# A change to a kernel

A Trainium2 kernel in raw Bass for eight cores. Each change is traced through the code before it is run; then its result is given, and at the end why.

## The inputs

From the reference program:

~~~python
D_MODEL = 1024
BATCH = 8
SEQ = 4096
DEPTH = 2
HEAD_DIM = 64
ATTN_GROUPS = ((128, 1), (512, 4), (2048, 16))
HEADS_PER_GROUP = 4
N_ATTN_HEADS = HEADS_PER_GROUP * len(ATTN_GROUPS)
ATTN_WIDTH = N_ATTN_HEADS * HEAD_DIM
ATTN_OUT_WIDTH = HEADS_PER_GROUP * HEAD_DIM
ROT_DIM = HEAD_DIM // 4
ROPE_THETA = 500000.0
POOL_WINDOWS = (2, 4, 8, 16)
POOL_WIDTH = D_MODEL // 2
POOL_GROUP = POOL_WIDTH // len(POOL_WINDOWS)
N_BRANCH = 2
IN_WIDTH = 3 * ATTN_WIDTH + POOL_WIDTH + N_BRANCH * D_MODEL
D_FF = (8 * D_MODEL // 3 + 127) // 128 * 128
CONV_WIDTH = 3
PLE_DIM = 256
DN_ALPHA = (2.0 * DEPTH) ** 0.25
DN_BETA = (8.0 * DEPTH) ** -0.25
LN_EPS = 1e-5
NEG_INF = -1e30
def setup_inputs(seed: int = 0) -> dict:
    key = jax.random.key(seed)
    ks = iter(jax.random.split(key, 32))
    def nrm(shape, scale):
        return jax.random.normal(next(ks), shape, jnp.float32) * scale
    return {
        "x": nrm((BATCH, SEQ, D_MODEL), 1.0),
        "p": nrm((DEPTH, BATCH, SEQ, PLE_DIM), 1.0),
        "ln0_g": 1.0 + nrm((D_MODEL,), 0.02),
        "ln0_b": nrm((D_MODEL,), 0.02),
        "w_in": nrm((DEPTH, D_MODEL, IN_WIDTH), D_MODEL ** -0.5),
        "w_attn_out": nrm((DEPTH, ATTN_OUT_WIDTH, D_MODEL), ATTN_OUT_WIDTH ** -0.5),
        "w_pool": nrm((DEPTH, len(POOL_WINDOWS), POOL_GROUP, POOL_GROUP), POOL_GROUP ** -0.5),
        "pool_scale": 1.0 + nrm((DEPTH, POOL_WIDTH), 0.02),
        "w_pool_out": nrm((DEPTH, POOL_WIDTH, D_MODEL), POOL_WIDTH ** -0.5),
        "w_o": nrm((DEPTH, D_MODEL, D_MODEL), DN_BETA * D_MODEL ** -0.5),
        "ln1_g": 1.0 + nrm((DEPTH, D_MODEL), 0.02),
        "ln1_b": nrm((DEPTH, D_MODEL), 0.02),
        "w_up": nrm((DEPTH, D_MODEL, 2 * D_FF), D_MODEL ** -0.5),
        "conv_w": nrm((DEPTH, CONV_WIDTH, 2 * D_FF), CONV_WIDTH ** -0.5),
        "conv_b": nrm((DEPTH, 2 * D_FF), 0.02),
        "w_down": nrm((DEPTH, D_FF, D_MODEL), DN_BETA * D_FF ** -0.5),
        "w_ple": nrm((DEPTH, PLE_DIM, D_MODEL), PLE_DIM ** -0.5),
        "w_ple_gate": nrm((DEPTH, D_MODEL, D_MODEL), D_MODEL ** -0.5),
        "ln2_g": 1.0 + nrm((DEPTH, D_MODEL), 0.02),
        "ln2_b": nrm((DEPTH, D_MODEL), 0.02),
    }
~~~

## The kernel

This version passes the check below. Parts that the changes do not touch are left out, as marked.

~~~python
import math
from contextlib import ExitStack
import numpy as np
import concourse.bass as bass
import concourse.mybir as mybir
from concourse.bass_utils import run_bass_kernel_spmd
F32 = mybir.dt.float32
BF16 = mybir.dt.bfloat16
AF = mybir.ActivationFunctionType
ALU = mybir.AluOpType
S = 4096
D = 1024
KC = 8
TB = 512
NB = S // TB
L = 2
IN_W = 4864
DFF = 2816
NFF = 22
PLE = 256
ALPHA = (2.0 * L) ** 0.25
EPS = 1e-5
DIL = (1, 4, 16)
ROPE_THETA = 500000.0
COMPUTE = ("pe", "act", "dve", "pool")
class _Rec:
    def __getattr__(self, name):
        def f(*a, **k):
            return (name, a, k)
        return f
class Sched:
    NDMA = 24
    def __init__(self, nc, es):
        self.nc = nc
        self.engs = ("pe", "act", "dve", "pool", "sp")
        self.ops = {e: [] for e in self.engs}
        self.cnt = {e: 0 for e in COMPUTE}
        self.sem = {e: es.enter_context(nc.semaphore("c_" + e)) for e in COMPUTE}
        self.nd = {"sp": self.NDMA, "pool": 2, "act": 12}
        self.dsem = {q: [es.enter_context(nc.semaphore("d_%s%d" % (q, i))) for i in range(self.nd[q])]
                     for q in ("sp", "pool", "act")}
        self.ndma = {"sp": 0, "pool": 0, "act": 0}
        self.waited = {e: {} for e in self.engs}
# ... lines 44 to 47 left out
    def _deps(self, eng, reads, writes):
        toks = []
# ... lines 50 to 71 left out
        return list(need.values())
    def _record(self, tok, reads, writes):
        for k in reads:
            lst = self.readers.setdefault(k, [])
# ... lines 76 to 80 left out
    def op(self, eng, fn, reads=(), writes=()):
        waits = self._deps(eng, reads, writes)
        self.cnt[eng] += 1
        tok = (self.sem[eng], self.cnt[eng], eng)
        self.ops[eng].append((waits, fn(_Rec()), self.sem[eng], 1))
        self._record(tok, reads, writes)
    def dma(self, q, out, in_, reads=(), writes=()):
        i = self.ndma[q]
        self.ndma[q] += 1
        sem = self.dsem[q][i % self.nd[q]]
        prev = 16 * (i // self.nd[q])
        val = prev + 16
        waits = self._deps(q, reads, writes)
        if prev > 0 and self.waited[q].get(id(sem), 0) < prev:
            waits.append((sem, prev))
            self.waited[q][id(sem)] = prev
        tok = (sem, val, "dma")
        self.ops[q].append((waits, ("dma_start", (), dict(out=out, in_=in_)), sem, 16))
        self._record(tok, reads, writes)
        self.all_dma_tokens.append(tok)
        return tok
    def barrier(self):
        toks = [(self.sem[e], self.cnt[e], "bar") for e in COMPUTE if self.cnt[e] > 0]
        latest = {}
        pool_sems = set(id(x) for x in self.dsem["pool"])
        for t in self.all_dma_tokens:
            if id(t[0]) in pool_sems:
                continue
            latest[id(t[0])] = t
        toks.extend((t[0], t[1], "bar") for t in latest.values())
        for e in self.engs:
            self.pending[e].extend(toks)
        self.lastw = {k: v for k, v in self.lastw.items() if isinstance(k, tuple) and k[0] == "wb"}
        self.readers = {}
    def final_wait(self, tokens):
        self.pending["sp"].extend(tokens)
        self.ops["sp"].append((self._deps("sp", (), ()), None, None, 0))
    def emit(self, block):
        def runner(e):
            def f(eng):
                for (waits, fn, sem, inc) in self.ops[e]:
                    for (s_, v_) in waits:
                        eng.wait_ge(s_, v_)
                    if fn is not None:
                        getattr(eng, fn[0])(*fn[1], **fn[2]).then_inc(sem, inc)
            return f
# ... lines 127 to 131 left out
WEIGHTS = [
# ... lines 133 to 136 left out
def build_program(n_layers=L, dump=False, stop=None):
    nc = bass.Bass("TRN2", target_bir_lowering=False)
    es = ExitStack()
    with es:
        def din(name, shape, dt=F32):
            return nc.dram_tensor(name, list(shape), dt, kind="ExternalInput").ap()
        xT = din("xT", [D, S])
        pT = din("pT", [L, PLE, S])
        wf = {n: din(n, [L * k * c // 1024, 1024]) for (n, k, c) in WEIGHTS}
        wb = {n: nc.dram_tensor(n + "_b", [L, k, c], BF16, kind="Internal").ap() for (n, k, c) in WEIGHTS}
# ... lines 147 to 155 left out
        yT = nc.dram_tensor("yT", [D, S], F32, kind="ExternalOutput").ap()
        hA = nc.dram_tensor("hA", [D, S], F32, kind="Internal").ap()
        hB = nc.dram_tensor("hB", [D, S], F32, kind="Internal").ap()
        hAb = nc.dram_tensor("hAb", [D, S], BF16, kind="Internal").ap()
        hBb = nc.dram_tensor("hBb", [D, S], BF16, kind="Internal").ap()
        dbg = {}
        if dump:
            for nm in ("d_h0", "d_h1", "d_h2"):
                dbg[nm] = nc.dram_tensor(nm, [D, S], F32, kind="ExternalOutput").ap()
            dbg["d_o"] = nc.dram_tensor("d_o", [128, 2 * S], F32, kind="ExternalOutput").ap()
        def fm(ap):
            return ap.rearrange("(k p) t -> p k t", p=128)
        sc = Sched(nc, es)
        ucount = [0]
        def uname(n):
            ucount[0] += 1
            return "%s_u%d" % (n, ucount[0])
        def sb(name, shape, dt=F32):
            return es.enter_context(nc.sbuf_tensor(name, list(shape), dt))
        ones_f = sb("ones_f", [128, 128])
# ... lines 176 to 181 left out
        lnv = sb("lnv_s", [128, 2 + 4 * L, KC])
        psc = sb("psc_s", [128, L, 4])
        cw = sb("cw_s", [128, L, 4, 2 * NFF])
        icnt = sb("icnt_s", [128, 2, 4, 8])
        banks = [es.enter_context(nc.psum_tensor("bank%d" % i, [128, 512], F32)) for i in range(7)]
        bankT = es.enter_context(nc.psum_tensor("bankT", [128, 1024], BF16))
        B8 = banks + [bankT.bitcast(F32)]
# ... lines 189 to 207 left out
        def issue_late_cast():
            if late_casts:
                a_ = late_casts.pop(0)
                sc.dma("pool", a_[0], a_[1], writes=[a_[2]])
        def issue_early_cast(after):
            if early_casts:
                a_ = early_casts.pop(0)
                sc.dma("pool", a_[0], a_[1], reads=after, writes=[a_[2]])
# ... lines 216 to 223 left out
        sc.op("dve", lambda e: e.tensor_copy(out=mask_b[:].rearrange("p a b -> p (a b)"), in_=mask_f[:]),
              reads=["mask_f"], writes=["mask_b"])
        def ln_acc(r, rkey, kc, tmp, eng="pool"):
            sq, acs, acq = tmp["sq"], tmp["acs"], tmp["acq"]
            j = kc % 2
            if kc == 0:
                sc.op("act", lambda e: e.activation(out=acq[:], in_=r[:, kc, :], func=AF.Square), reads=[(rkey, kc)], writes=["acq"])
                if eng == "pool":
                    sc.op("pool", lambda e: e.tensor_copy(out=acs[:], in_=r[:, kc, :]), reads=[(rkey, kc)], writes=["acs"])
                else:
                    sc.op("act", lambda e: e.activation(out=acs[:], in_=r[:, kc, :], func=AF.Copy), reads=[(rkey, kc)], writes=["acs"])
            else:
                sc.op("act", lambda e: e.activation(out=sq[:, j, :], in_=r[:, kc, :], func=AF.Square), reads=[(rkey, kc)], writes=[("sq", j)])
                sc.op(eng, lambda e: e.tensor_tensor(out=acs[:], in0=acs[:], in1=r[:, kc, :], op=ALU.add), reads=[(rkey, kc), "acs"], writes=["acs"])
                sc.op(eng, lambda e: e.tensor_tensor(out=acq[:], in0=acq[:], in1=sq[:, j, :], op=ALU.add), reads=[("sq", j), "acq"], writes=["acq"])
        def ln_stats(r, rkey, tmp):
            mean, var, acs, acq = tmp["mean"], tmp["var"], tmp["acs"], tmp["acq"]
            b_sum, b_sq = banks[5], banks[6]
# ... lines 242 to 254 left out
            sc.op("dve", lambda e: e.scalar_tensor_tensor(out=mean[:], in0=mean[:], scalar=-1.0, in1=var[:],
                                                          op0=ALU.mult, op1=ALU.mult),
                  reads=["mean", "var"], writes=["mean"])
        def ln_apply_steps(r, rkey, gi, bi, outs, outs_b, tmp, on_done=None, cast_eng="pool"):
            mean, var, yb = tmp["mean"], tmp["var"], tmp.get("yb")
            def chunk(kc):
                kk = (rkey, kc)
                sc.op("dve", lambda e: e.tensor_tensor(out=r[:, kc, :], in0=r[:, kc, :], in1=var[:], op=ALU.mult),
                      reads=[kk, "var"], writes=[kk])
                sc.op("dve", lambda e: e.tensor_tensor(out=r[:, kc, :], in0=r[:, kc, :], in1=mean[:], op=ALU.add),
                      reads=[kk, "mean"], writes=[kk])
                sc.op("act", lambda e: e.activation(out=r[:, kc, :], in_=r[:, kc, :], func=AF.Identity,
                                                    bias=lnv[:, bi, kc:kc + 1], scale=lnv[:, gi, kc:kc + 1]),
                      reads=[kk, "lnv"], writes=[kk])
                if outs_b:
                    if cast_eng == "act":
                        sc.op("act", lambda e: e.activation(out=yb[:, kc, :], in_=r[:, kc, :], func=AF.Copy), reads=[kk], writes=[("yb", kc)])
                    else:
                        sc.op(cast_eng, lambda e: e.tensor_copy(out=yb[:, kc, :], in_=r[:, kc, :]), reads=[kk], writes=[("yb", kc)])
            def fin():
                toks = []
                allk = [(rkey, kc) for kc in range(KC)]
                for (dap, dkey) in outs:
                    toks.append(sc.dma("act", dap, r[:], reads=allk, writes=[dkey]))
                for (dap, dkey) in outs_b:
                    sc.dma("act", dap, yb[:], reads=[("yb", kc) for kc in range(KC)], writes=[dkey])
                if on_done is not None:
                    on_done(toks)
            return [(lambda kc=kc: chunk(kc)) for kc in range(KC)] + [fin]
        final_tokens = []
        with ExitStack() as ph:
            def psb(name, shape, dt=F32):
                return ph.enter_context(nc.sbuf_tensor(uname(name), list(shape), dt))
# ... lines 288 to 301 left out
                for st_ in ln_apply_steps(r, rk, 0, 1, outs, [(fm(hAb)[:, :, bs], ("hAb", b))], tmp,
                                          on_done=(lambda toks: final_tokens.append(toks[-1])) if dump else None, cast_eng="act"):
                    st_()
            sc.barrier()
        for l in range(n_layers):
            g1, b1, g2, b2 = 2 + 4 * l, 3 + 4 * l, 4 + 4 * l, 5 + 4 * l
            lay = ExitStack()
            oT_all = lay.enter_context(nc.sbuf_tensor("oT_all%d" % l, [128, 2, S], BF16))
            with ExitStack() as ph:
                def psb(name, shape, dt=F32):
                    return ph.enter_context(nc.sbuf_tensor(uname(name), list(shape), dt))
                QT = [psb("QT%d" % g, [128, S], BF16) for g in range(3)]
                KT = [psb("KT%d" % g, [128, S], BF16) for g in range(3)]
                VT = [psb("VT%d" % g, [128, S], BF16) for g in range(3)]
# ... lines 316 to 491 left out
            with ExitStack() as ph:
                def psb(name, shape, dt=F32):
                    return ph.enter_context(nc.sbuf_tensor(uname(name), list(shape), dt))
# ... lines 495 to 518 left out
                nring = [0]
                def wload(wname, c0, width=512):
                    s_ = nring[0] % 6
                    nring[0] += 1
                    view = wb[wname][l].rearrange("(k p) n -> p k n", p=128)
                    sc.dma("sp", wr[:, s_, :, 0:width], view[:, :, c0:c0 + width], reads=[("wb", wname, l)], writes=[("wr", s_)])
                    return s_
                def load_block(b):
                    sl = b % 2
                    sc.dma("act", hb2[:, sl], fm(hAb)[:, :, b * TB:(b + 1) * TB], reads=[("hAb", b)], writes=[("hb", sl)])
                    if b > 0:
                        sc.dma("act", hh2[:, sl, :, 0:8], fm(hAb)[:, :, b * TB - 8:b * TB], reads=[("hAb", b - 1)], writes=[("hh0", sl)])
                    else:
                        sc.op("pool", lambda e: e.memset(hh2[:, sl, :, 0:8], 0.0), writes=[("hh0", sl)])
                    if b < NB - 1:
                        sc.dma("act", hh2[:, sl, :, 8:16], fm(hAb)[:, :, (b + 1) * TB:(b + 1) * TB + 8], reads=[("hAb", b + 1)], writes=[("hh1", sl)])
                    else:
                        sc.op("pool", lambda e: e.memset(hh2[:, sl, :, 8:16], 0.0), writes=[("hh1", sl)])
# ... lines 537 to 540 left out
                for b in (range(NB) if runD else ()):
# ... lines 542 to 639 left out
                    for oc in range(KC):
# ... lines 641 to 644 left out
                        for kc in range(KC):
                            sc.op("pe", lambda e, kc=kc, o4=o4, s_o=s_o, bk=bk: e.matmul(bk[:], wr[:, s_o, kc, o4:o4 + 128], mT[:, kc, :],
                                                                                    start=(kc == 0), stop=(kc == KC - 1)),
                                  reads=[("wr", s_o), ("mT", kc)], writes=[bkey])
                        sc.op("dve", lambda e, oc=oc, bk=bk: e.scalar_tensor_tensor(out=r[:, oc, :], in0=hf[:, oc, :], scalar=ALPHA, in1=bk[:],
                                                                                   op0=ALU.mult, op1=ALU.add),
                              reads=["hf", bkey], writes=[("r", oc)])
                        ln_acc(r, "r", oc, tmp)
                    ln_stats(r, "r", tmp)
                    outs = [(fm(hB)[:, :, bs], ("hB", b))]
                    if dump and l == 0:
                        outs.append((fm(dbg["d_h1"])[:, :, bs], ("d_h1", b)))
                    pend_steps = ln_apply_steps(r, "r", g1, b1, outs, [(fm(hBb)[:, :, bs], ("hBb", b))], tmp,
                                                on_done=(lambda toks: final_tokens.append(toks[-1])) if (dump and l == 0) else None)
                while pend_steps:
                    pend_steps.pop(0)()
                sc.barrier()
            with ExitStack() as ph:
                def psb(name, shape, dt=F32):
                    return ph.enter_context(nc.sbuf_tensor(uname(name), list(shape), dt))
                hf = psb("hfE", [128, KC, TB])
                hb2 = psb("hbE", [128, 2, KC, TB], BF16)
                hh2 = psb("hbhE", [128, 2, KC, 16], BF16)
                pf = psb("pfE", [128, 2, TB])
                pb = psb("pbE", [128, 2, TB], BF16)
                wr = psb("wrE", [128, 6, KC, 512], BF16)
                wple = psb("wple", [128, 2, 1024], BF16)
                aext = psb("aext", [128, 3, 514])
                yv = psb("yv", [128, 2, TB])
                yg = psb("yg", [128, 2, TB])
                gT = psb("gT", [128, NFF, TB], BF16)
                sg = psb("sgE", [128, 2, TB])
                r = psb("rE", [128, KC, TB])
                tmp = dict(sq=psb("sqE", [128, 2, TB]), mean=psb("meanE", [128, TB]), var=psb("varE", [128, TB]),
                           yb=psb("ybE", [128, KC, TB], BF16), acs=psb("acsE", [128, TB]), acq=psb("acqE", [128, TB]))
                sc.dma("sp", wple[:], wb["w_ple"][l].rearrange("(k p) n -> p k n", p=128), reads=[("wb", "w_ple", l)], writes=["wple"])
                wuv = wb["w_up"][l].rearrange("(k p) n -> p k n", p=128)
                wdv = wb["w_down"][l].rearrange("(k p) n -> p k n", p=128)
                wgv = wb["w_ple_gate"][l].rearrange("(k p) n -> p k n", p=128)
                nring = [0]
                def wload(wname, c0, width=512):
                    s_ = nring[0] % 6
                    nring[0] += 1
                    view = wb[wname][l].rearrange("(k p) n -> p k n", p=128)
                    sc.dma("sp", wr[:, s_, :, 0:width], view[:, :, c0:c0 + width], reads=[("wb", wname, l)], writes=[("wr", s_)])
                    return s_
                last = (l == n_layers - 1)
                def load_block(b):
                    sl = b % 2
                    sc.dma("act", hb2[:, sl], fm(hBb)[:, :, b * TB:(b + 1) * TB], reads=[("hBb", b)], writes=[("hb", sl)])
                    if b > 0:
                        sc.dma("act", hh2[:, sl, :, 0:8], fm(hBb)[:, :, b * TB - 8:b * TB], reads=[("hBb", b - 1)], writes=[("hh0", sl)])
                    else:
                        sc.op("pool", lambda e: e.memset(hh2[:, sl, :, 0:8], 0.0), writes=[("hh0", sl)])
                    if b < NB - 1:
                        sc.dma("act", hh2[:, sl, :, 8:16], fm(hBb)[:, :, (b + 1) * TB:(b + 1) * TB + 8], reads=[("hBb", b + 1)], writes=[("hh1", sl)])
                    else:
                        sc.op("pool", lambda e: e.memset(hh2[:, sl, :, 8:16], 0.0), writes=[("hh1", sl)])
                runE = stop not in ("A", "A2", "B", "C", "D")
                pend_steps = []
                if runE:
                    load_block(0)
                for b in (range(NB) if runE else ()):
                    bs = slice(b * TB, (b + 1) * TB)
                    sl = b % 2
                    if b + 1 < NB:
                        load_block(b + 1)
                    issue_late_cast()
                    sc.dma("act", hf[:], fm(hB)[:, :, bs], reads=[("hB", b)], writes=["hf"])
                    hb = hb2[:, sl]
                    hbh = hh2[:, sl, :, 7:9]
                    hbk = ("hb", sl)
                    hhk = [("hh0", sl), ("hh1", sl)]
                    sc.dma("act", pf[:], pT[l].rearrange("(k p) t -> p k t", p=128)[:, :, bs], writes=["pf"])
                    sc.op("pool", lambda e: e.tensor_copy(out=pb[:], in_=pf[:]), reads=["pf"], writes=["pb"])
                    n_a = 0
                    deferred = None
                    for i in range(NFF):
                        if i % 4 == 0:
                            wid = 512 if i + 4 <= NFF else 128 * (NFF - i)
                            s_v = wload("w_up", DFF + 128 * i, wid)
                            s_g = wload("w_up", 128 * i, wid)
                        o4 = (i % 4) * 128
                        jp = i % 2
                        for which in (0, 1):
                            s_w = s_v if which == 0 else s_g
                            ch = (NFF + i) if which == 0 else i
                            jm = n_a % 3
                            jh = 3 + n_a % 2
                            n_a += 1
                            bk, bkey = B8[jm], "bank%d" % jm
                            bh, bhkey = B8[jh], "bank%d" % jh
                            for kc in range(KC):
                                sc.op("pe", lambda e, kc=kc: e.matmul(bk[:], wr[:, s_w, kc, o4:o4 + 128], hb[:, kc, :],
                                                                      start=(kc == 0), stop=(kc == KC - 1)),
                                      reads=[("wr", s_w), hbk], writes=[bkey])
                            for kc in range(KC):
                                sc.op("pe", lambda e, kc=kc: e.matmul(bh[:, 0:2], wr[:, s_w, kc, o4:o4 + 128], hbh[:, kc, :],
                                                                      start=(kc == 0), stop=(kc == KC - 1)),
                                      reads=[("wr", s_w)] + hhk, writes=[bhkey])
                            yo, yk = (yv, ("yv", jp)) if which == 0 else (yg, ("yg", jp))
                            w0, w1, w2, bb = (cw[:, l, q, ch:ch + 1] for q in range(4))
                            ja = (n_a - 1) % 3
                            ak = ("aext", ja)
                            sc.op("act", lambda e: e.activation(out=aext[:, ja, 1:513], in_=bk[:], func=AF.Copy), reads=[bkey], writes=[ak])
                            sc.op("act", lambda e: e.activation(out=aext[:, ja, 0:514:513], in_=bh[:, 0:2], func=AF.Copy), reads=[bhkey], writes=[ak])
                            if which == 0:
                                sc.op("act", lambda e: e.activation(out=yo[:, jp, :], in_=bk[:], func=AF.Identity, bias=bb, scale=w1),
                                      reads=[bkey, "cw"], writes=[yk])
                            else:
                                sc.op("dve", lambda e: e.tensor_scalar(out=yo[:, jp, :], in0=aext[:, ja, 1:513], scalar1=w1, scalar2=bb,
                                                                       op0=ALU.mult, op1=ALU.add),
                                      reads=[ak, "cw"], writes=[yk])
                            sc.op("dve", lambda e: e.scalar_tensor_tensor(out=yo[:, jp, :], in0=aext[:, ja, 0:512], scalar=w0,
                                                                          in1=yo[:, jp, :], op0=ALU.mult, op1=ALU.add),
                                  reads=[ak, "cw", yk], writes=[yk])
                            sc.op("dve", lambda e: e.scalar_tensor_tensor(out=yo[:, jp, :], in0=aext[:, ja, 2:514], scalar=w2,
                                                                          in1=yo[:, jp, :], op0=ALU.mult, op1=ALU.add),
                                  reads=[ak, "cw", yk], writes=[yk])
                            if deferred is not None and which == 0:
                                deferred()
                                deferred = None
                        def fin(i=i, jp=jp):
                            sc.op("act", lambda e: e.activation(out=yg[:, jp, :], in_=yg[:, jp, :], func=AF.Gelu),
                                  reads=[("yg", jp)], writes=[("yg", jp)])
                            sc.op("pool", lambda e: e.tensor_tensor(out=gT[:, i, :], in0=yg[:, jp, :], in1=yv[:, jp, :], op=ALU.mult),
                                  reads=[("yg", jp), ("yv", jp)], writes=[("gT", i)])
                        deferred = fin
                        if i >= 1 and i % 2 == 1 and pend_steps:
                            pend_steps.pop(0)()
                    deferred()
                    deferred = None
                    while pend_steps:
                        pend_steps.pop(0)()
                    n_o = 0
                    for half in range(2):
                        s_wd = []
                        for piece in range(3):
                            cnt = min(8, NFF - 8 * piece)
                            s_ = nring[0] % 6
                            nring[0] += 1
                            sc.dma("sp", wr[:, s_, 0:cnt, :], wdv[:, 8 * piece:8 * piece + cnt, 512 * half:512 * half + 512],
                                   reads=[("wb", "w_down", l)], writes=[("wr", s_)])
                            s_wd.append(s_)
                        s_pg = wload("w_ple_gate", 512 * half)
                        for o_ in range(4):
                            oc = 4 * half + o_
                            o4 = 128 * o_
                            ocs = slice(128 * oc, 128 * oc + 128)
                            st_ = n_o % 2
                            n_o += 1
                            ids = (0, 1, 2) if st_ == 0 else (3, 4, 7)
                            X0, X1, X2 = (B8[q] for q in ids)
                            k0, k1, k2_ = ("bank%d" % q for q in ids)
                            for i in range(NFF):
                                sc.op("pe", lambda e, i=i, sw=s_wd[i // 8]: e.matmul(X0[:], wr[:, sw, i % 8, o4:o4 + 128], gT[:, i, :],
                                                                                 start=(i == 0), stop=(i == NFF - 1)),
                                      reads=[("wr", s_wd[i // 8]), ("gT", i)], writes=[k0])
                            for k2 in range(2):
                                sc.op("pe", lambda e, k2=k2: e.matmul(X1[:], wple[:, k2, ocs], pb[:, k2, :], start=(k2 == 0), stop=(k2 == 1)),
                                      reads=["wple", "pb"], writes=[k1])
                            for kc in range(KC):
                                sc.op("pe", lambda e, kc=kc: e.matmul(X2[:], wr[:, s_pg, kc, o4:o4 + 128], hb[:, kc, :],
                                                                      start=(kc == 0), stop=(kc == KC - 1)),
                                      reads=[("wr", s_pg), hbk], writes=[k2_])
                            sc.op("act", lambda e: e.activation(out=sg[:, st_, :], in_=X2[:], func=AF.Sigmoid), reads=[k2_], writes=[("sg", st_)])
                            sc.op("dve", lambda e: e.tensor_tensor(out=sg[:, st_, :], in0=X1[:], in1=sg[:, st_, :], op=ALU.mult),
                                  reads=[k1, ("sg", st_)], writes=[("sg", st_)])
                            sc.op("dve", lambda e: e.scalar_tensor_tensor(out=r[:, oc, :], in0=hf[:, oc, :], scalar=ALPHA, in1=X0[:],
                                                                          op0=ALU.mult, op1=ALU.add),
                                  reads=["hf", k0], writes=[("r", oc)])
                            sc.op("dve", lambda e: e.tensor_tensor(out=r[:, oc, :], in0=r[:, oc, :], in1=sg[:, st_, :], op=ALU.add),
                                  reads=[("r", oc), ("sg", st_)], writes=[("r", oc)])
                            ln_acc(r, "r", oc, tmp)
                    ln_stats(r, "r", tmp)
                    if last:
                        outs, outs_b = [(fm(yT)[:, :, bs], ("yT", b))], []
                    else:
                        outs, outs_b = [(fm(hA)[:, :, bs], ("hA", b))], [(fm(hAb)[:, :, bs], ("hAb", b))]
                    if dump and l == 0:
                        outs.append((fm(dbg["d_h2"])[:, :, bs], ("d_h2", b)))
                    def done(toks, last=last):
                        if last:
                            final_tokens.append(toks[0])
                        if dump and l == 0:
                            final_tokens.append(toks[-1])
                    pend_steps = ln_apply_steps(r, "r", g2, b2, outs, outs_b, tmp, on_done=done)
                while pend_steps:
                    pend_steps.pop(0)()
                sc.barrier()
            lay.close()
            while late_casts:
                issue_late_cast()
        sc.final_wait([(t[0], t[1], "fin") for t in final_tokens])
        with nc.Block() as block:
            sc.emit(block)
    return nc
def _consts():
    pos = np.arange(S, dtype=np.float32)
    inv_freq = (ROPE_THETA ** (-np.arange(0, 16, 2, dtype=np.float32) / 16.0)).astype(np.float32)
    ang = pos[None, :] * inv_freq[:, None]
    cos, sin = np.cos(ang).astype(np.float32), np.sin(ang).astype(np.float32)
    cosT = np.ones((128, S), np.float32)
# ... lines 848 to 871 left out
    return dict(cosT=cosT, sinT=sinT, rmat=rmat, ident=ident, mask3=mask3, icnt=icnt)
def _vec(v):
    return np.ascontiguousarray(np.asarray(v, np.float32).reshape(-1, 128).T)
# ... lines 875 to 880 left out
    lnv = np.zeros((128, 2 + 4 * L, KC), np.float32)
# ... lines 882 to 905 left out
def kernel(**inputs):
    nc = build_program()
    maps = make_in_maps(inputs, 8)
    res = run_bass_kernel_spmd(nc, maps, core_ids=list(range(8)))
    out = np.stack([np.ascontiguousarray(np.asarray(r["yT"], np.float32).T) for r in res.results], axis=0)
    return out.astype(np.float32)
~~~

## The check

Each version is built for the chip and then run in the instruction-level simulator with its race detector on. The run must end, and the outputs must be finite and agree with the reference within bounds. A version can fail by a data race, a semaphore race, a deadlock, NaN or inf, wrong values, a read of memory that it has not written, or a refusal by the build. The simulator fills memory that was never written with NaN and refuses most reads of bytes that still belong to an earlier tile.

## Change 1, to the kernel above

~~~diff
--- before.py
+++ after.py
@@ -17,6 +17,8 @@
 IN_W = 4864
 DFF = 2816
 NFF = 22
+TE = 456
+NE = -(-S // TE)
 PLE = 256
 ALPHA = (2.0 * L) ** 0.25
 EPS = 1e-5
@@ -662,122 +664,158 @@
             with ExitStack() as ph:
                 def psb(name, shape, dt=F32):
                     return ph.enter_context(nc.sbuf_tensor(uname(name), list(shape), dt))
-                hf = psb("hfE", [128, KC, TB])
-                hb2 = psb("hbE", [128, 2, KC, TB], BF16)
-                hh2 = psb("hbhE", [128, 2, KC, 16], BF16)
-                pf = psb("pfE", [128, 2, TB])
-                pb = psb("pbE", [128, 2, TB], BF16)
+                hf = psb("hfE", [128, KC, TE])
+                hb2 = psb("hbE", [128, 2, KC, TE + 2], BF16)
+                pf = psb("pfE", [128, 2, TE])
+                pb = psb("pbE", [128, 2, TE], BF16)
                 wr = psb("wrE", [128, 6, KC, 512], BF16)
                 wple = psb("wple", [128, 2, 1024], BF16)
-                aext = psb("aext", [128, 3, 514])
-                yv = psb("yv", [128, 2, TB])
-                yg = psb("yg", [128, 2, TB])
-                gT = psb("gT", [128, NFF, TB], BF16)
-                sg = psb("sgE", [128, 2, TB])
-                r = psb("rE", [128, KC, TB])
-                tmp = dict(sq=psb("sqE", [128, 2, TB]), mean=psb("meanE", [128, TB]), var=psb("varE", [128, TB]),
-                           yb=psb("ybE", [128, KC, TB], BF16), acs=psb("acsE", [128, TB]), acq=psb("acqE", [128, TB]))
+                yv = psb("yv", [128, 3, TE])
+                yg = psb("yg", [128, 3, TE])
+                gT = psb("gT", [128, NFF, TE], BF16)
+                sg = psb("sgE", [128, 2, TE])
+                r2 = psb("rE", [128, 2, KC, TE])
+                sq = psb("sqE", [128, 2, TE])
+                mean = psb("meanE", [128, TE])
+                var = psb("varE", [128, TE])
+                acs = psb("acsE", [128, TE])
+                acq = psb("acqE", [128, TE])
+                yb = psb("ybE", [128, KC, TE], BF16)
                 sc.dma("sp", wple[:], wb["w_ple"][l].rearrange("(k p) n -> p k n", p=128), reads=[("wb", "w_ple", l)], writes=["wple"])
-                wuv = wb["w_up"][l].rearrange("(k p) n -> p k n", p=128)
                 wdv = wb["w_down"][l].rearrange("(k p) n -> p k n", p=128)
-                wgv = wb["w_ple_gate"][l].rearrange("(k p) n -> p k n", p=128)
                 nring = [0]
+                nbank = [0]
+                last = (l == n_layers - 1)
                 def wload(wname, c0, width=512):
                     s_ = nring[0] % 6
                     nring[0] += 1
                     view = wb[wname][l].rearrange("(k p) n -> p k n", p=128)
                     sc.dma("sp", wr[:, s_, :, 0:width], view[:, :, c0:c0 + width], reads=[("wb", wname, l)], writes=[("wr", s_)])
                     return s_
-                last = (l == n_layers - 1)
+                def next_bank():
+                    q = nbank[0] % 8
+                    nbank[0] += 1
+                    return B8[q], "bank%d" % q
+                def spans(b):
+                    t0 = TE * b
+                    return t0, min(TE, S - t0)
                 def load_block(b):
                     sl = b % 2
-                    sc.dma("act", hb2[:, sl], fm(hBb)[:, :, b * TB:(b + 1) * TB], reads=[("hBb", b)], writes=[("hb", sl)])
-                    if b > 0:
-                        sc.dma("act", hh2[:, sl, :, 0:8], fm(hBb)[:, :, b * TB - 8:b * TB], reads=[("hBb", b - 1)], writes=[("hh0", sl)])
-                    else:
-                        sc.op("pool", lambda e: e.memset(hh2[:, sl, :, 0:8], 0.0), writes=[("hh0", sl)])
-                    if b < NB - 1:
-                        sc.dma("act", hh2[:, sl, :, 8:16], fm(hBb)[:, :, (b + 1) * TB:(b + 1) * TB + 8], reads=[("hBb", b + 1)], writes=[("hh1", sl)])
-                    else:
-                        sc.op("pool", lambda e: e.memset(hh2[:, sl, :, 8:16], 0.0), writes=[("hh1", sl)])
+                    t0, n = spans(b)
+                    lo, hi = max(t0 - 1, 0), min(t0 + n + 1, S)
+                    off = lo - (t0 - 1)
+                    keys = [("hBb", q) for q in range(lo // TB, (hi - 1) // TB + 1)]
+                    if b == 0:
+                        sc.op("pool", lambda e: e.memset(hb2[:, sl, :, 0:1], 0.0), writes=[("hb", sl)])
+                    if b == NE - 1:
+                        sc.op("pool", lambda e: e.memset(hb2[:, sl, :, n + 1:n + 2], 0.0), writes=[("hb", sl)])
+                    sc.dma("sp", hb2[:, sl, :, off:off + hi - lo], fm(hBb)[:, :, lo:hi], reads=keys, writes=[("hb", sl)])
+                def stats_steps(r, rk, n):
+                    def mm():
+                        b_sum, k_sum = next_bank()
+                        b_sq, k_sq = next_bank()
+                        sc.op("pe", lambda e: e.matmul(b_sum[:, 0:n], ones_f[:], acs[:, 0:n], start=True, stop=True), reads=["acs", "ones_f"], writes=[k_sum])
+                        sc.op("pe", lambda e: e.matmul(b_sq[:, 0:n], ones_f[:], acq[:, 0:n], start=True, stop=True), reads=["acq", "ones_f"], writes=[k_sq])
+                        sc.op("act", lambda e: e.activation(out=mean[:, 0:n], in_=b_sum[:, 0:n], func=AF.Copy, scale=1.0 / D), reads=[k_sum], writes=["mean"])
+                        sc.op("dve", lambda e: e.tensor_tensor(out=var[:, 0:n], in0=mean[:, 0:n], in1=mean[:, 0:n], op=ALU.mult), reads=["mean"], writes=["var"])
+                        sc.op("dve", lambda e: e.scalar_tensor_tensor(out=var[:, 0:n], in0=b_sq[:, 0:n], scalar=1.0 / D, in1=var[:, 0:n],
+                                                                      op0=ALU.mult, op1=ALU.subtract), reads=[k_sq, "var"], writes=["var"])
+                        sc.op("dve", lambda e: e.tensor_scalar(out=var[:, 0:n], in0=var[:, 0:n], scalar1=EPS, scalar2=None, op0=ALU.add), reads=["var"], writes=["var"])
+                    def root():
+                        sc.op("act", lambda e: e.activation(out=var[:, 0:n], in_=var[:, 0:n], func=AF.Sqrt), reads=["var"], writes=["var"])
+                        sc.op("dve", lambda e: e.reciprocal(out=var[:, 0:n], in_=var[:, 0:n]), reads=["var"], writes=["var"])
+                        sc.op("dve", lambda e: e.scalar_tensor_tensor(out=mean[:, 0:n], in0=mean[:, 0:n], scalar=-1.0, in1=var[:, 0:n],
+                                                                      op0=ALU.mult, op1=ALU.mult), reads=["mean", "var"], writes=["mean"])
+                    return [mm, root]
+                def apply_steps(r, rk, b, n, t0):
+                    def chunk(kc):
+                        kk = (rk, kc)
+                        sc.op("dve", lambda e: e.tensor_tensor(out=r[:, kc, 0:n], in0=r[:, kc, 0:n], in1=var[:, 0:n], op=ALU.mult), reads=[kk, "var"], writes=[kk])
+                        sc.op("dve", lambda e: e.tensor_tensor(out=r[:, kc, 0:n], in0=r[:, kc, 0:n], in1=mean[:, 0:n], op=ALU.add), reads=[kk, "mean"], writes=[kk])
+                    def affine(kc):
+                        kk = (rk, kc)
+                        if not last:
+                            sc.op("act", lambda e: e.activation(out=yb[:, kc, 0:n], in_=r[:, kc, 0:n], func=AF.Identity,
+                                                                bias=lnv[:, b2, kc:kc + 1], scale=lnv[:, g2, kc:kc + 1]), reads=[kk, "lnv"], writes=[("yb", kc)])
+                        sc.op("act", lambda e: e.activation(out=r[:, kc, 0:n], in_=r[:, kc, 0:n], func=AF.Identity,
+                                                            bias=lnv[:, b2, kc:kc + 1], scale=lnv[:, g2, kc:kc + 1]), reads=[kk, "lnv"], writes=[kk])
+                    def store():
+                        allk = [(rk, kc) for kc in range(KC)]
+                        dst = yT if last else hA
+                        tok = sc.dma("act", fm(dst)[:, :, t0:t0 + n], r[:, :, 0:n], reads=allk, writes=[("hE", l, b)])
+                        if last:
+                            final_tokens.append(tok)
+                        else:
+                            sc.dma("act", fm(hAb)[:, :, t0:t0 + n], yb[:, :, 0:n], reads=[("yb", kc) for kc in range(KC)], writes=[("hEb", l, b)])
+                    out = [lambda: chunk(0)]
+                    for kc in range(1, KC):
+                        out.append(lambda kc=kc: (affine(kc - 1), chunk(kc)))
+                    out.append(lambda: affine(KC - 1))
+                    out.append(store)
+                    return out
                 runE = stop not in ("A", "A2", "B", "C", "D")
-                pend_steps = []
+                pend = []
                 if runE:
                     load_block(0)
-                for b in (range(NB) if runE else ()):
-                    bs = slice(b * TB, (b + 1) * TB)
+                for b in (range(NE) if runE else ()):
+                    t0, n = spans(b)
                     sl = b % 2
-                    if b + 1 < NB:
-                        load_block(b + 1)
+                    hb = hb2[:, sl]
+                    hbk = [("hb", sl)]
+                    r = r2[:, sl]
+                    rk = "r%d" % sl
                     issue_late_cast()
-                    sc.dma("act", hf[:], fm(hB)[:, :, bs], reads=[("hB", b)], writes=["hf"])
-                    hb = hb2[:, sl]
-                    hbh = hh2[:, sl, :, 7:9]
-                    hbk = ("hb", sl)
-                    hhk = [("hh0", sl), ("hh1", sl)]
-                    sc.dma("act", pf[:], pT[l].rearrange("(k p) t -> p k t", p=128)[:, :, bs], writes=["pf"])
-                    sc.op("pool", lambda e: e.tensor_copy(out=pb[:], in_=pf[:]), reads=["pf"], writes=["pb"])
-                    n_a = 0
                     deferred = None
                     for i in range(NFF):
                         if i % 4 == 0:
                             wid = 512 if i + 4 <= NFF else 128 * (NFF - i)
                             s_v = wload("w_up", DFF + 128 * i, wid)
                             s_g = wload("w_up", 128 * i, wid)
+                        if i == 8:
+                            hkeys = [("hB", q) for q in range(t0 // TB, (t0 + n - 1) // TB + 1)]
+                            sc.dma("sp", hf[:, :, 0:n], fm(hB)[:, :, t0:t0 + n], reads=hkeys, writes=["hf"])
+                            sc.dma("sp", pf[:, :, 0:n], pT[l].rearrange("(k p) t -> p k t", p=128)[:, :, t0:t0 + n], writes=["pf"])
+                            if b + 1 < NE:
+                                load_block(b + 1)
+                        if i == 16:
+                            sc.op("act", lambda e: e.activation(out=pb[:, :, 0:n], in_=pf[:, :, 0:n], func=AF.Copy), reads=["pf"], writes=["pb"])
                         o4 = (i % 4) * 128
-                        jp = i % 2
+                        jp = i % 3
                         for which in (0, 1):
                             s_w = s_v if which == 0 else s_g
                             ch = (NFF + i) if which == 0 else i
-                            jm = n_a % 3
-                            jh = 3 + n_a % 2
-                            n_a += 1
-                            bk, bkey = B8[jm], "bank%d" % jm
-                            bh, bhkey = B8[jh], "bank%d" % jh
+                            bk, bkey = next_bank()
                             for kc in range(KC):
-                                sc.op("pe", lambda e, kc=kc: e.matmul(bk[:], wr[:, s_w, kc, o4:o4 + 128], hb[:, kc, :],
+                                sc.op("pe", lambda e, kc=kc: e.matmul(bk[:, 0:n + 2], wr[:, s_w, kc, o4:o4 + 128], hb[:, kc, 0:n + 2],
                                                                       start=(kc == 0), stop=(kc == KC - 1)),
-                                      reads=[("wr", s_w), hbk], writes=[bkey])
-                            for kc in range(KC):
-                                sc.op("pe", lambda e, kc=kc: e.matmul(bh[:, 0:2], wr[:, s_w, kc, o4:o4 + 128], hbh[:, kc, :],
-                                                                      start=(kc == 0), stop=(kc == KC - 1)),
-                                      reads=[("wr", s_w)] + hhk, writes=[bhkey])
+                                      reads=[("wr", s_w)] + hbk, writes=[bkey])
                             yo, yk = (yv, ("yv", jp)) if which == 0 else (yg, ("yg", jp))
                             w0, w1, w2, bb = (cw[:, l, q, ch:ch + 1] for q in range(4))
-                            ja = (n_a - 1) % 3
-                            ak = ("aext", ja)
-                            sc.op("act", lambda e: e.activation(out=aext[:, ja, 1:513], in_=bk[:], func=AF.Copy), reads=[bkey], writes=[ak])
-                            sc.op("act", lambda e: e.activation(out=aext[:, ja, 0:514:513], in_=bh[:, 0:2], func=AF.Copy), reads=[bhkey], writes=[ak])
-                            if which == 0:
-                                sc.op("act", lambda e: e.activation(out=yo[:, jp, :], in_=bk[:], func=AF.Identity, bias=bb, scale=w1),
-                                      reads=[bkey, "cw"], writes=[yk])
-                            else:
-                                sc.op("dve", lambda e: e.tensor_scalar(out=yo[:, jp, :], in0=aext[:, ja, 1:513], scalar1=w1, scalar2=bb,
-                                                                       op0=ALU.mult, op1=ALU.add),
-                                      reads=[ak, "cw"], writes=[yk])
-                            sc.op("dve", lambda e: e.scalar_tensor_tensor(out=yo[:, jp, :], in0=aext[:, ja, 0:512], scalar=w0,
-                                                                          in1=yo[:, jp, :], op0=ALU.mult, op1=ALU.add),
-                                  reads=[ak, "cw", yk], writes=[yk])
-                            sc.op("dve", lambda e: e.scalar_tensor_tensor(out=yo[:, jp, :], in0=aext[:, ja, 2:514], scalar=w2,
-                                                                          in1=yo[:, jp, :], op0=ALU.mult, op1=ALU.add),
-                                  reads=[ak, "cw", yk], writes=[yk])
+                            sc.op("act", lambda e: e.activation(out=yo[:, jp, 0:n], in_=bk[:, 1:n + 1], func=AF.Identity, bias=bb, scale=w1),
+                                  reads=[bkey, "cw"], writes=[yk])
+                            sc.op("dve", lambda e: e.scalar_tensor_tensor(out=yo[:, jp, 0:n], in0=bk[:, 0:n], scalar=w0,
+                                                                          in1=yo[:, jp, 0:n], op0=ALU.mult, op1=ALU.add),
+                                  reads=[bkey, "cw", yk], writes=[yk])
+                            sc.op("dve", lambda e: e.scalar_tensor_tensor(out=yo[:, jp, 0:n], in0=bk[:, 2:n + 2], scalar=w2,
+                                                                          in1=yo[:, jp, 0:n], op0=ALU.mult, op1=ALU.add),
+                                  reads=[bkey, "cw", yk], writes=[yk])
                             if deferred is not None and which == 0:
                                 deferred()
                                 deferred = None
                         def fin(i=i, jp=jp):
-                            sc.op("act", lambda e: e.activation(out=yg[:, jp, :], in_=yg[:, jp, :], func=AF.Gelu),
+                            sc.op("act", lambda e: e.activation(out=yg[:, jp, 0:n], in_=yg[:, jp, 0:n], func=AF.Gelu),
                                   reads=[("yg", jp)], writes=[("yg", jp)])
-                            sc.op("pool", lambda e: e.tensor_tensor(out=gT[:, i, :], in0=yg[:, jp, :], in1=yv[:, jp, :], op=ALU.mult),
+                            sc.op("pool", lambda e: e.tensor_tensor(out=gT[:, i, 0:n], in0=yg[:, jp, 0:n], in1=yv[:, jp, 0:n], op=ALU.mult),
                                   reads=[("yg", jp), ("yv", jp)], writes=[("gT", i)])
                         deferred = fin
-                        if i >= 1 and i % 2 == 1 and pend_steps:
-                            pend_steps.pop(0)()
+                        if pend and i >= 1:
+                            pend.pop(0)()
                     deferred()
-                    deferred = None
-                    while pend_steps:
-                        pend_steps.pop(0)()
+                    while pend:
+                        pend.pop(0)()
                     n_o = 0
                     for half in range(2):
+                        s_pg = wload("w_ple_gate", 512 * half)
                         s_wd = []
                         for piece in range(3):
                             cnt = min(8, NFF - 8 * piece)
@@ -786,51 +824,46 @@
                             sc.dma("sp", wr[:, s_, 0:cnt, :], wdv[:, 8 * piece:8 * piece + cnt, 512 * half:512 * half + 512],
                                    reads=[("wb", "w_down", l)], writes=[("wr", s_)])
                             s_wd.append(s_)
-                        s_pg = wload("w_ple_gate", 512 * half)
                         for o_ in range(4):
                             oc = 4 * half + o_
                             o4 = 128 * o_
                             ocs = slice(128 * oc, 128 * oc + 128)
                             st_ = n_o % 2
                             n_o += 1
-                            ids = (0, 1, 2) if st_ == 0 else (3, 4, 7)
-                            X0, X1, X2 = (B8[q] for q in ids)
-                            k0, k1, k2_ = ("bank%d" % q for q in ids)
+                            X1, k1 = next_bank()
+                            X2, k2_ = next_bank()
+                            X0, k0 = next_bank()
+                            for kc in range(KC):
+                                sc.op("pe", lambda e, kc=kc: e.matmul(X2[:, 0:n], wr[:, s_pg, kc, o4:o4 + 128], hb[:, kc, 1:n + 1],
+                                                                      start=(kc == 0), stop=(kc == KC - 1)),
+                                      reads=[("wr", s_pg)] + hbk, writes=[k2_])
+                            for k2 in range(2):
+                                sc.op("pe", lambda e, k2=k2: e.matmul(X1[:, 0:n], wple[:, k2, ocs], pb[:, k2, 0:n], start=(k2 == 0), stop=(k2 == 1)),
+                                      reads=["wple", "pb"], writes=[k1])
                             for i in range(NFF):
-                                sc.op("pe", lambda e, i=i, sw=s_wd[i // 8]: e.matmul(X0[:], wr[:, sw, i % 8, o4:o4 + 128], gT[:, i, :],
+                                sc.op("pe", lambda e, i=i, sw=s_wd[i // 8]: e.matmul(X0[:, 0:n], wr[:, sw, i % 8, o4:o4 + 128], gT[:, i, 0:n],
                                                                                  start=(i == 0), stop=(i == NFF - 1)),
                                       reads=[("wr", s_wd[i // 8]), ("gT", i)], writes=[k0])
-                            for k2 in range(2):
-                                sc.op("pe", lambda e, k2=k2: e.matmul(X1[:], wple[:, k2, ocs], pb[:, k2, :], start=(k2 == 0), stop=(k2 == 1)),
-                                      reads=["wple", "pb"], writes=[k1])
-                            for kc in range(KC):
-                                sc.op("pe", lambda e, kc=kc: e.matmul(X2[:], wr[:, s_pg, kc, o4:o4 + 128], hb[:, kc, :],
-                                                                      start=(kc == 0), stop=(kc == KC - 1)),
-                                      reads=[("wr", s_pg), hbk], writes=[k2_])
-                            sc.op("act", lambda e: e.activation(out=sg[:, st_, :], in_=X2[:], func=AF.Sigmoid), reads=[k2_], writes=[("sg", st_)])
-                            sc.op("dve", lambda e: e.tensor_tensor(out=sg[:, st_, :], in0=X1[:], in1=sg[:, st_, :], op=ALU.mult),
+                            sc.op("act", lambda e: e.activation(out=sg[:, st_, 0:n], in_=X2[:, 0:n], func=AF.Sigmoid), reads=[k2_], writes=[("sg", st_)])
+                            sc.op("dve", lambda e: e.tensor_tensor(out=sg[:, st_, 0:n], in0=X1[:, 0:n], in1=sg[:, st_, 0:n], op=ALU.mult),
                                   reads=[k1, ("sg", st_)], writes=[("sg", st_)])
-                            sc.op("dve", lambda e: e.scalar_tensor_tensor(out=r[:, oc, :], in0=hf[:, oc, :], scalar=ALPHA, in1=X0[:],
+                            sc.op("dve", lambda e: e.scalar_tensor_tensor(out=sg[:, st_, 0:n], in0=hf[:, oc, 0:n], scalar=ALPHA, in1=sg[:, st_, 0:n],
                                                                           op0=ALU.mult, op1=ALU.add),
-                                  reads=["hf", k0], writes=[("r", oc)])
-                            sc.op("dve", lambda e: e.tensor_tensor(out=r[:, oc, :], in0=r[:, oc, :], in1=sg[:, st_, :], op=ALU.add),
-                                  reads=[("r", oc), ("sg", st_)], writes=[("r", oc)])
-                            ln_acc(r, "r", oc, tmp)
-                    ln_stats(r, "r", tmp)
-                    if last:
-                        outs, outs_b = [(fm(yT)[:, :, bs], ("yT", b))], []
-                    else:
-                        outs, outs_b = [(fm(hA)[:, :, bs], ("hA", b))], [(fm(hAb)[:, :, bs], ("hAb", b))]
-                    if dump and l == 0:
-                        outs.append((fm(dbg["d_h2"])[:, :, bs], ("d_h2", b)))
-                    def done(toks, last=last):
-                        if last:
-                            final_tokens.append(toks[0])
-                        if dump and l == 0:
-                            final_tokens.append(toks[-1])
-                    pend_steps = ln_apply_steps(r, "r", g2, b2, outs, outs_b, tmp, on_done=done)
-                while pend_steps:
-                    pend_steps.pop(0)()
+                                  reads=["hf", ("sg", st_)], writes=[("sg", st_)])
+                            sc.op("dve", lambda e: e.tensor_tensor(out=r[:, oc, 0:n], in0=X0[:, 0:n], in1=sg[:, st_, 0:n], op=ALU.add),
+                                  reads=[k0, ("sg", st_)], writes=[(rk, oc)])
+                            rk_ = (rk, oc)
+                            if oc == 0:
+                                sc.op("act", lambda e: e.activation(out=acq[:, 0:n], in_=r[:, 0, 0:n], func=AF.Square), reads=[rk_], writes=["acq"])
+                            else:
+                                jq = oc % 2
+                                sc.op("act", lambda e: e.activation(out=sq[:, jq, 0:n], in_=r[:, oc, 0:n], func=AF.Square), reads=[rk_], writes=[("sq", jq)])
+                                a0, a0k = (r[:, 0, 0:n], (rk, 0)) if oc == 1 else (acs[:, 0:n], "acs")
+                                sc.op("pool", lambda e: e.tensor_tensor(out=acs[:, 0:n], in0=a0, in1=r[:, oc, 0:n], op=ALU.add), reads=[a0k, rk_], writes=["acs"])
+                                sc.op("pool", lambda e: e.tensor_tensor(out=acq[:, 0:n], in0=acq[:, 0:n], in1=sq[:, jq, 0:n], op=ALU.add), reads=["acq", ("sq", jq)], writes=["acq"])
+                    pend = stats_steps(r, rk, n) + apply_steps(r, rk, b, n, t0)
+                while pend:
+                    pend.pop(0)()
                 sc.barrier()
             lay.close()
             while late_casts:
~~~

### Trace

1. Hunks in order.
 - Constants: `TE = 456`, `NE = -(-S // TE)`.
 - Phase E buffers: token width 512 becomes 456. `hb2` becomes 458 wide, `hh2` and `aext` go, `yv`/`yg` get three slots, `r` becomes `r2` with two.
 - `next_bank` rotates all eight PSUM banks. `load_block` is one sp DMA plus edge memsets.
 - `stats_steps` and `apply_steps` replace `ln_stats` and `ln_apply_steps` in phase E and are put off into the next block.
 - Main loop: `hf`, `pf` and the next `hb` load move to sp at `i == 8`; `pb` moves to ACT at `i == 16`. The halo matmuls go, and the convolution taps read PSUM.
 - Down part: gate weights load first, PE order is X2, X1, X0, the residual goes through `sg`, and the accumulation is inlined.
 - The output keys become `("hE", l, b)` and `("hEb", l, b)`; the dump branch goes.

2. Block arithmetic. 8 × 456 = 3648, so `NE` = 9 and the last block has n = 448.
 - b = 0: `lo` = 0, `hi` = 457, `off` = 1. The DMA fills columns 1..457 and the memset fills column 0. Matmuls read 0:458, all written.
 - b = 4: t0 = 1824, `lo` = 1823, `hi` = 2281, 458 columns from 0.
 - b = 8: `lo` = 3647, `hi` = 4096, 449 columns 0..448. The memset fills n+1 = 449, and reads cover 0:450.
 No stale or unwritten column is read.

3. Is any other narrow tile read past n? In block 8 the accesses to `gT`, `pb`, `sg`, `acs`, `acq`, `sq`, `mean`, `var`, `yb` and `r` are all cut at 0:n, and their writers use the same n. `pf` and `hf` also load 0:n. Closed by those slices.

4. Space, bytes per partition in phase E.
 - Old: 16384+16384+512+4096+2048+49152+4096+6168+4096+4096+22528+4096+16384+4096+8192+8192 = 170520.
 - New: 14592+14656+3648+1824+49152+4096+5472+5472+20064+3648+29184+3648+7296+7296 = 170048.
 The phase shrinks by 472 bytes despite the second `r`, so no space failure arises here.

5. PSUM shape and convolution. `bk[:, 0:n + 2]` is at most 458 fp32 = 1832 bytes, inside the 2048-byte bank that the Trainium skill's PSUM page gives one matmul. Column 0 is token t0−1. The output is w1·bk[1:n+1] + bb, plus w0·bk[0:n], plus w2·bk[2:n+2]. These are the taps `aext` gave. At the sequence ends zero input columns give a zero projection, as the old zeroed halo did.

6. PSUM collisions: can ACT and DVE read one bank together? The skill's page makes even two reads an error. ACT reads `bk` and writes `yk`; the first DVE op lists `reads=[bkey, "cw", yk]`, so it waits for ACT. The second DVE op follows on DVE through `yk`. X2 is read by ACT only, X1 and X0 by DVE only, `b_sum` by ACT, `b_sq` by DVE. A bank is reused eight allocations later; that PE write names the same key, and the readers were recorded. The body of `_deps` is partly left out; its read/write key discipline is what both versions rest on.

7. Bank 7 is `bankT.bitcast(F32)`, 1024 bf16 = 512 fp32, under key "bank7" as before. Banks 5 and 6, formerly for `ln_stats`, join the rotation. Phase D's use of them is separated by `sc.barrier()`.

8. Operand legality. No DVE op takes two PSUM tensors: `b_sq` with `var`, `X1` with `sg`, `X0` with `sg`, `bk` with `yo`. Pool touches only SBUF: `r`, `acs`, `acq`, `sq`, `yg`, `yv`, `gT`, `hb2`. The moving operand `hb[:, kc, 1:n + 1]` starts 2 bytes in, and the skill's SBUF page asks only for element alignment. All PSUM writes are fp32 matmuls.

9. Load ordering. `load_block(b + 1)` at `i == 8` writes slot (b+1)%2, last read by block b−1's matmuls, recorded under the same `("hb", sl)`. At b = 7 the memset for block 8 waits for block 6's readers, and the sp DMA follows the memset through the shared key. `hf` waits for DVE readers of block b−1. `pf` waits for its ACT reader. `pb` at `i == 16` waits for block b−1's PE reads and precedes this block's X1 matmuls.

10. Weight ring. Twelve `w_up` loads and eight down-phase loads per block use six slots. A half holds four slots (gate plus 8, 8, 6 row groups), and a `w_up` pair holds two, so no live slot is overwritten in program order. A load into a used slot lists `writes=[("wr", s_)]` and waits for its PE readers.

11. Deferred steps. `pend` has 2 + 1 + 7 + 1 + 1 = 12 entries, popped at i = 1..12 of the next block. Do closures catch the wrong block? `r`, `rk`, `n`, `b`, `t0` are parameters, and `op` calls `fn(_Rec())` at once. `fin` binds `i` and `jp` and runs inside its own block, so its n is right. `acs` and `acq` are read by `mm` at i = 1, before the oc loop rewrites them. `mean` and `var` finish with the pops.

12. Accumulation. oc = 0: ACT squares into `acq`. oc = 1: Pool sets `acs` = r[0] + r[1], reading `(rk, 0)`. oc = 2..7 add on. All eight chunks enter both sums. The in-place `chunk` waits for those Pool and ACT readers, since they are recorded under `(rk, oc)`. Variance is b_sq/D − mean², then EPS, root, reciprocal and −mean·rstd, which is consistent with `r*var + mean`.

13. `r2` reuse. Block b's store reads all `(rk, kc)` and is issued during block b+1. Block b+2's first DVE write of that slot waits for the DMA token. `yb` is rewritten by the next block's `affine`, which likewise waits on the yb store.

14. Renamed output keys: layer 1 reads `("hAb", b)`, while layer 0 now writes under `("hEb", l, b)`. Is that a lost edge? `sc.barrier()` at the end of phase E pushes the latest token of every sp and act DMA semaphore to every engine, and it clears `lastw` anyway. The final while loop drains `pend` before that barrier. For the last layer each yT token enters `final_tokens`, nine stores over twelve act semaphores.

15. Deadlock: every wait names a token made earlier in the program, and each queue runs in program order, so no cycle can form. Semaphore reuse keeps `waits.append((sem, prev))` in `dma`. In phase E `issue_late_cast()` is called nine times rather than eight, and any casts left would still drain in the closing while loop.

16. No fault was found. The riskiest new access is DVE reading `bk` beside ACT, closed by `reads=[bkey, "cw", yk]`; next is the renamed hAb key, closed by the barrier. What remains open are left-out bodies such as `_deps`. The forecast is a pass.

Verdict before the run: it passes the check (chance of passing: 90 in 100).

### Result

The version passed the check. It also gave the right result on a Trainium2 chip.

## Why change 1 passed

A near version failed with a data race:

~~~text
RaceCondition: Single-core race (core 0)
WRITE(hbE_u55) without proper synchronization with prior op WRITE(hbE_u55) that updates d_sp13 to 64, but this WRITE only waited on d_sp13 >= 48. The prior op is SDMA packets on HWDGE queue of SP (qSPDynamicHW) engines 0,1,2,3,4,5,6,7,8,9,10,11,12,13,14,15 (#85 on engine 0).
The two writes touch different bytes of one aligned 4-byte SBUF block, which the hardware read-modify-writes as a unit.
[cut]
~~~

From that version to this one:

~~~diff
--- before.py
+++ after.py
@@ -706,9 +706,9 @@
                     off = lo - (t0 - 1)
                     keys = [("hBb", q) for q in range(lo // TB, (hi - 1) // TB + 1)]
+                    if b == 0:
+                        sc.op("pool", lambda e: e.memset(hb2[:, sl, :, 0:1], 0.0), writes=[("hb", sl)])
+                    if b == NE - 1:
+                        sc.op("pool", lambda e: e.memset(hb2[:, sl, :, n + 1:n + 2], 0.0), writes=[("hb", sl)])
                     sc.dma("sp", hb2[:, sl, :, off:off + hi - lo], fm(hBb)[:, :, lo:hi], reads=keys, writes=[("hb", sl)])
-                    if b == 0:
-                        sc.op("pool", lambda e: e.memset(hb2[:, sl, :, 0:1], 0.0), writes=[("hbl", sl)])
-                    if b == NE - 1:
-                        sc.op("pool", lambda e: e.memset(hb2[:, sl, :, n + 1:n + 2], 0.0), writes=[("hbr", sl)])
                 def stats_steps(r, rk, n):
                     def mm():
@@ -762,5 +762,5 @@
                     sl = b % 2
                     hb = hb2[:, sl]
-                    hbk = [("hb", sl), ("hbl", sl), ("hbr", sl)]
+                    hbk = [("hb", sl)]
                     r = r2[:, sl]
                     rk = "r%d" % sl
~~~

The delicate place is the zero edge column of `hb2`. One `kc` row is 458 bf16, 916 bytes, a multiple of 4. In block 0 the Pool memset writes column 0 (bytes 0–1) and the sp load writes from column 1 (bytes 2–3), inside one aligned 4-byte block. In block 8 the load ends at column 448 (bytes 896–897) and the memset takes column 449 (bytes 898–899), again one block. No byte is written twice, yet the message says the hardware read-modify-writes that block as a unit. This rule comes from the message.

The version holds because both memsets carry `writes=[("hb", sl)]` and stand before `sc.dma("sp", hb2[:, sl, :, off:off + hi - lo], ...)` with the same key, so the load waits for Pool.

The near version issued the memsets after the load under `("hbl", sl)` and `("hbr", sl)`. The key table saw no conflict. The message fits: the prior write is an SP load taking `d_sp13` to 64, and the later write had waited only for 48. That write must be a memset: only the memsets and the loads write `hb2`, and two loads of one slot share bytes, while the message says different bytes. The message names no block, but `d_sp13` reaches 64 at the 86th sp DMA, and block 8's load is at least the 172nd, so it is block 0. The original kernel kept its halo in `hh2`, apart from the body, with 8-column pieces of 16 bytes that share no 4-byte block.

The trace in hindsight. The forecast was right. Step 9 decided it: "the sp DMA follows the memset through the shared key", which is the line the near version lacked. The trace did not see why that order matters: step 2 treats columns 0 and 1, and 448 and 449, only as coverage, and step 16 ranked PSUM sharing and the `hAb` key as the riskiest, not this edge. Step 14's "it clears `lastw` anyway" is loose, since `barrier` keeps the `"wb"` keys, and step 9 states the memset order for block 8 only, not for block 0. Steps 6, 9 and 13 rest on `_deps` and `_record`, partly left out; the pass settles that these keys order the accesses in the simulator, and the chip run gave the right result.

To carry over. When an edge column and a DMA body move into one 2-byte-element tile, check whether they share an aligned 4-byte block. If they do, order the two writes, here by one key, even though their bytes are disjoint.
